# A change to a kernel

A Trainium2 kernel in Tile. Each change is traced through the code before it is run; then its result is given, and at the end why.

## The inputs

From the reference program:

~~~python
D_MODEL = 2048
BATCH = 1
SEQ = 256
DEPTH = 1
N_MIXERS = 4
MEM_LEN = 256
RMS_EPS = 1e-6
NEG = -1e30
BIG = 1e30
SSD_EXPAND = 2
SSD_D_INNER = SSD_EXPAND * D_MODEL
SSD_HEAD_DIM = 64
SSD_N_HEADS = SSD_D_INNER // SSD_HEAD_DIM
SSD_N_GROUPS = 8
SSD_HPG = SSD_N_HEADS // SSD_N_GROUPS
SSD_D_STATE = 128
SSD_CONV = 4
SSD_CHUNK = 128
SSD_CONV_DIM = SSD_D_INNER + 2 * SSD_N_GROUPS * SSD_D_STATE
SSD_IN_DIM = SSD_D_INNER + SSD_CONV_DIM + SSD_N_HEADS
NSA_HEAD_DIM = 128
NSA_N_HEADS = D_MODEL // NSA_HEAD_DIM
NSA_KV_GROUPS = 4
NSA_HPG = NSA_N_HEADS // NSA_KV_GROUPS
NSA_KV_DIM = NSA_KV_GROUPS * NSA_HEAD_DIM
NSA_CMP_BLOCK = 32
NSA_CMP_STRIDE = 16
NSA_CMP_HIDDEN = 256
NSA_SLC_BLOCK = 64
NSA_TOPK = 16
NSA_N_LOCAL = 2
NSA_WINDOW = 512
NSA_Q_BLOCK = 64
NSA_WIN_Q_BLOCK = 128
NSA_IN_DIM = NSA_N_HEADS * NSA_HEAD_DIM + 6 * NSA_KV_DIM + 3 * NSA_N_HEADS
SGU_CHUNK = 128
SGU_WIDTH = 2 * D_MODEL
SGU_GROUPS = 8
SGU_GROUP_DIM = SGU_WIDTH // SGU_GROUPS
XA_HEADS = 4
~~~

The reference program's inputs, by name, type and shape:

~~~text
x: float32 [1, 256, 2048]
mem: float32 [1, 256, 2048]
norm_pre: float32 [1, 3, 2048]
norm_post: float32 [1, 3, 2048]
norm_mem: float32 [1, 2048]
ssd_w_in: float32 [1, 2048, 10304]
ssd_conv_w: float32 [1, 4, 6144]
ssd_conv_b: float32 [1, 6144]
ssd_dt_bias: float32 [1, 64]
ssd_a_log: float32 [1, 64]
ssd_d: float32 [1, 64]
ssd_norm_g: float32 [1, 4096]
ssd_w_out: float32 [1, 4096, 2048]
nsa_w_in: float32 [0, 2048, 5168]
nsa_cmp_pos: float32 [0, 2, 32, 128]
nsa_cmp_w1: float32 [0, 2, 4096, 256]
nsa_cmp_w2: float32 [0, 2, 256, 128]
nsa_w_out: float32 [0, 2048, 2048]
sgu_w_in: float32 [0, 2048, 8192]
sgu_b_in: float32 [0, 8192]
sgu_ln_g: float32 [0, 4096]
sgu_w_spatial: float32 [0, 8, 128, 128]
sgu_b_spatial: float32 [0, 8, 128]
sgu_w_out: float32 [0, 4096, 2048]
pool_w_in: float32 [0, 2048, 2048]
pool_w_group: float32 [0, 4, 512, 512]
pool_scale: float32 [0, 4, 512]
pool_w_out: float32 [0, 2048, 2048]
xa_w_q: float32 [1, 2048, 512]
xa_w_kv: float32 [1, 2048, 1024]
xa_w_o: float32 [1, 512, 2048]
ffn_w_up: float32 [1, 2048, 11264]
ffn_conv_w: float32 [1, 3, 11264]
ffn_conv_b: float32 [1, 11264]
ffn_w_down: float32 [1, 5632, 2048]
~~~

## The kernel

This version passes the check below.

~~~python
from contextlib import ExitStack, nullcontext
import concourse.bass as bass
import concourse.tile as tile
from concourse import mybir
from concourse._compat import with_exitstack
F32 = mybir.dt.float32
FR = mybir.dt.float32r
I32 = mybir.dt.int32
AF = mybir.ActivationFunctionType
OP = mybir.AluOpType
T = 256
DM = 2048
KD = DM // 128
DI = 4096
NH = 64
NG = 8
NP = DI // 128
XH = 4
FH = 5632
NF = FH // 128
EPS = 1e-6
SETS = ((0, 15), (15, 30), (30, 44))
GS = 16
PV = {}
_o = 0
for _n, _w in (("pre", 3 * KD), ("post", 3 * KD), ("gmem", KD), ("cw", 48 * 4), ("cb", 48), ("ng", NP),
               ("dsk", NP), ("fw", 2 * NF * 3), ("fb", 2 * NF), ("dtb", 1)):
    PV[_n] = _o
    _o += _w
PVN = _o
RAW_BUFS, SPLIT_BUFS = 3, 4
class Slot:
    def __init__(self):
        self.lanes, self.pe, self.early, self.late, self.tail, self.opener = [], {}, [], [], [], None
@with_exitstack
def hybrid_layer_kernel(ctx, tc, xT, memT, pvd, alog, w_dt, w_in, w_kv, w_q, w_out, w_o, w_up, w_dn, out):
    nc = tc.nc
    V, S, P, PE = nc.vector, nc.scalar, nc.gpsimd, nc.tensor
    consts = ctx.enter_context(tc.tile_pool(name="consts", bufs=1))
    rawp = ctx.enter_context(tc.tile_pool(name="raw", bufs=RAW_BUFS))
    splitp = ctx.enter_context(tc.tile_pool(name="split", bufs=SPLIT_BUFS))
    psum = ctx.enter_context(tc.tile_pool(name="psum", bufs=1, space=bass.MemoryType.PSUM))
    dram = ctx.enter_context(tc.tile_pool(name="dram", bufs=1, space=bass.MemoryType.DRAM))
    pv = consts.tile([128, PVN], F32, name="pv")
    H = consts.tile([128, KD, 2 * T], FR, name="H")
    G = consts.tile([128, GS, 2 * T], FR, name="G")
    m = consts.tile([128, KD, T], F32, name="m")
    jp = consts.tile([128, 128], I32, name="jp")
    ident = consts.tile([128, 128], F32, name="ident")
    tri = consts.tile([128, 128], F32, name="tri")
    after = consts.tile([128, 128], F32, name="after")
    fold = consts.tile([128, 64], F32, name="fold")
    ones = consts.tile([128, 1], F32, name="ones")
    mhalf = consts.tile([128, 2], F32, name="mhalf")
    ry = consts.tile([128, 2], F32, name="ry")
    def col(name, j):
        return pv[:, PV[name] + j:PV[name] + j + 1]
    chunks, hi_t, lo_t, raw_t = [], {}, {}, {}
    state = {"dma": 0, "hi": 0, "lo": 0, "limit": 0}
    def issue_dma(c):
        src, n = chunks[c][:2]
        raw_t[c] = rawp.tile([128, 2048], F32, name="raw")
        nc.sync.dma_start(raw_t[c][:, :n], src)
    def dma_upto(c):
        while state["dma"] < min(c, len(chunks)):
            issue_dma(state["dma"])
            state["dma"] += 1
    def span(c, h):
        return h * 1024, min(chunks[c][1], (h + 1) * 1024)
    def split_hi(c, h):
        kind = chunks[c][2]
        if kind == "dt":
            if h == 0:
                hi = splitp.tile([128, 1024], FR, name="hi")
                lo = splitp.tile([128, 1024], FR, name="lo")
                hi_t[c, 0], lo_t[c, 0] = hi, lo
                r = raw_t[c][:, :1024].rearrange("p (k n) -> p k n", n=64)
                for t, q in ((hi, 0), (lo, 8)):
                    S.activation(t.rearrange("p (k a n) -> p k a n", a=2, n=64)[:, :, 0], r[:, q:q + 8], AF.Copy)
            return
        a, b = span(c, h)
        hi_t[c, h] = splitp.tile([128, 1024], FR, name="hi")
        S.activation(hi_t[c, h][:, :b - a], raw_t[c][:, a:b], AF.Copy)
    def split_lo(c, h):
        kind = chunks[c][2]
        if kind == "dt":
            if h == 0:
                r = raw_t[c][:, :1024].rearrange("p (k n) -> p k n", n=64)
                for t, q in ((hi_t[c, 0], 0), (lo_t[c, 0], 8)):
                    t4 = t.rearrange("p (k a n) -> p k a n", a=2, n=64)
                    V.tensor_tensor(t4[:, :, 1], r[:, q:q + 8], t4[:, :, 0].bitcast(F32), op=OP.subtract)
            return
        a, b = span(c, h)
        lo_t[c, h] = splitp.tile([128, 1024], FR, name="lo")
        V.tensor_tensor(lo_t[c, h][:, :b - a], raw_t[c][:, a:b], hi_t[c, h][:, :b - a].bitcast(F32),
                        op=OP.subtract)
    def hi_upto(e):
        while state["hi"] < min(e, 2 * len(chunks)):
            c, h = divmod(state["hi"], 2)
            dma_upto(c + 1)
            split_hi(c, h)
            state["hi"] += 1
    def split_upto(e):
        while state["lo"] < min(e, 2 * len(chunks)):
            c, h = divmod(state["lo"], 2)
            hi_upto(state["lo"] + 1)
            split_lo(c, h)
            state["lo"] += 1
            if h == 1:
                dma_upto(c + 1 + RAW_BUFS)
    def fill():
        if state["lo"] < state["hi"]:
            split_upto(state["lo"] + 1)
        hi_upto(min(state["hi"] + 1, state["limit"]))
        step()
    bg = []
    def step(n=1):
        while bg and n:
            if next(bg[0], bg) is bg:
                bg.pop(0)
            else:
                n -= 1
    def run(fn, *args):
        g = fn(*args)
        if hasattr(g, "__next__"):
            for _ in g:
                fill()
    def w_part(c, k, which):
        h, k = divmod(k, 8)
        return (hi_t if which == 0 else lo_t)[c, h][:, k * 128:(k + 1) * 128]
    slots = []
    def new_chunk(src, n, kind="w"):
        chunks.append((src, n, kind))
        return len(chunks) - 1
    def slot():
        slots.append(Slot())
        return len(slots) - 1
    hooked = {}
    def sl(i):
        return hooked.setdefault(i, Slot())
    def add_block(src, n, mov, post, lane_of=None):
        s = slot() if lane_of is None else lane_of
        c = new_chunk(src, n)
        slots[s].lanes.append((c, 0, mov, post, None))
        return s
    def mm3(ps, whi, wlo, xhi, xlo, start, stop):
        PE.matmul(ps, whi, xhi, start=start, stop=False)
        PE.matmul(ps, whi, xlo, start=False, stop=False)
        PE.matmul(ps, wlo, xhi, start=False, stop=stop)
    def hilo(dst, src, scale=None):
        hi, lo = dst
        if scale is None:
            S.activation(hi, src, AF.Copy)
            yield
            V.tensor_tensor(lo, src, hi.bitcast(F32), op=OP.subtract)
        else:
            S.activation(hi, src, AF.Copy, scale=scale)
            yield
            V.scalar_tensor_tensor(lo, src, scale, hi.bitcast(F32), op0=OP.mult, op1=OP.subtract)
    def now(g):
        for _ in g:
            pass
    def halves(t):
        return t[:, 0:T], t[:, T:2 * T]
    class Norm:
        def __init__(self, pool, dim, prior=None, keep=None, name="rb"):
            self.pool, self.dim, self.prior, self.keep, self.name, self.n = pool, dim, prior, keep, name, 0
        def add(self, sq, eng=None, last=False):
            if self.n == 0:
                self.accs = [sq]
            elif last:
                self.accs.append(sq)
            else:
                (eng or V).tensor_tensor(self.accs[0], self.accs[0], sq, op=OP.add)
            self.n += 1
        def split(self):
            self.accs = [self.accs[0][:, 0], self.accs[0][:, 1]]
        def pe1(self):
            ps = psum.tile([128, 512], F32, name="ms", bufs=2)
            for t in range(2):
                for i, a in enumerate(self.accs):
                    PE.matmul(ps[:, t:t + 1], a[:, t * 128:(t + 1) * 128], ones, start=(i == 0),
                              stop=(i == len(self.accs) - 1))
            v = self.pool.tile([128, 2], F32, name="nv", bufs=2)
            r = self.keep if self.keep is not None else self.pool.tile([128, 2], F32, name="nr", bufs=2)
            if self.prior is None:
                V.tensor_scalar(v, ps[:, 0:2], 1.0 / self.dim, EPS, op0=OP.mult, op1=OP.add)
            else:
                q = self.prior
                V.scalar_tensor_tensor(v, ps[:, 0:2], 1.0 / self.dim, q, op0=OP.mult, op1=OP.mult)
                V.tensor_tensor(v, v, q, op=OP.mult)
                V.tensor_scalar(v, v, EPS, None, op0=OP.add)
            P.tensor_tensor(r, v, mhalf, op=OP.pow)
            if self.prior is not None:
                P.tensor_tensor(r, r, self.prior, op=OP.mult)
            self.r = r
        def pe2(self, copy=True):
            ps = psum.tile([128, 512], F32, name="ms", bufs=2)
            for t in range(2):
                PE.transpose(ps[:, t * 128:(t + 1) * 128], self.r[:, t:t + 1].to_broadcast([128, 128]), ident)
            self.wide = ps[:, :T]
            if copy:
                self.rbc = self.pool.tile([128, T], F32, name=self.name, bufs=1 if self.name != "rb" else 2)
                V.tensor_copy(self.rbc, ps[:, :T])
    nc.scalar.dma_start(pv, pvd)
    P.iota(jp, pattern=[[1, 128]], base=0, channel_multiplier=-1)
    V.memset(ones, 1.0)
    V.memset(mhalf, -0.5)
    def make_consts():
        V.tensor_scalar(ident, jp, 0.0, None, op0=OP.is_equal)
        V.tensor_scalar(tri, jp, 0.0, None, op0=OP.is_ge)
        V.tensor_scalar(after, jp, 0.0, None, op0=OP.is_lt)
        V.tensor_tensor(fold, ident[:, 0:64], ident[:, 64:128], op=OP.add)
    phA = ExitStack()
    wA = phA.enter_context(tc.tile_pool(name="wA", bufs=1))
    B = {}
    movG = [G[:, k] for k in range(GS)]
    movH = [H[:, k] for k in range(KD)]
    x_norm = Norm(wA, DM, name="rx")
    def load_t(dst, src, j):
        nc.sync.dma_start(dst[:, 4 * j:4 * j + 4], src[:, 4 * j:4 * j + 4])
    def pair(k, t=None):
        return (m if t is None else t)[:, 2 * k:2 * k + 2]
    def x_sq(j):
        sq = wA.tile([128, 2, T], F32, name="rows" if j else "xacc", bufs=4 if j else 1)
        S.activation(sq, pair(j), AF.Square)
        x_norm.add(sq)
    def x_scaled(ps):
        t = wA.tile([128, T], F32, name="ev", bufs=2)
        V.tensor_tensor(t, ps[:, :T], x_norm.rbc, op=OP.mult)
        return t
    def behind(x):
        return tc.issue_after(x.ins) if x is not None else nullcontext()
    def x_h(j):
        def fn():
            for k in range(2 * j, 2 * j + 2):
                now(hilo(halves(H[:, k]), m[:, k], col("pre", k)))
        return fn
    def wide(rbc):
        return rbc[:, None, :].to_broadcast([128, 2, T])
    dtt = wA.tile([128, 2, NH], F32, name="dtt", bufs=1)
    acs = wA.tile([128, 2, NH], F32, name="acs", bufs=1)
    nrem = wA.tile([128, NH], F32, name="rem", bufs=1)
    nega = wA.tile([128, NH], F32, name="nega", bufs=1)
    rows_d = dram.tile([NH, T], F32, name="rows_d")
    def dt_mm(c):
        def fn(ps, k):
            w = (hi_t if k < 8 else lo_t)[c, 0][:, (k % 8) * 128:(k % 8 + 1) * 128]
            PE.matmul(ps[:, :T], w, H[:, k, 0:T], start=(k == 0), stop=False)
            PE.matmul(ps[:, :T], w, H[:, k, T:], start=False, stop=(k == KD - 1))
        return fn
    def dt_post(ps):
        t = wA.tile([128, T], F32, name="u", bufs=3)
        S.activation(t, x_scaled(ps), AF.Identity, bias=col("dtb", 0))
        B["dtT"] = t
    def dt2():
        ps = psum.tile([128, 512], F32, name="ms", bufs=2)
        for t in range(2):
            PE.matmul(ps[:, t * NH:(t + 1) * NH], B["dtT"][:, t * 128:(t + 1) * 128], fold, start=True, stop=True)
        n = 2 * NH
        w = wA.tile([128, 768], F32, name="dtw", bufs=1)
        x, a, e, z, z2, p = (w[:, i * n:(i + 1) * n] for i in range(6))
        S.activation(x, ps[:, :n], AF.Copy)
        S.activation(nega, nega, AF.Exp)
        yield
        V.scalar_tensor_tensor(a, x, -1.0, x, op0=OP.mult, op1=OP.min)
        S.activation(e, a, AF.Exp)
        yield
        V.tensor_scalar(a, e, 2.0, None, op0=OP.add)
        V.reciprocal(p, a)
        yield
        V.tensor_tensor(z, e, p, op=OP.mult)
        V.tensor_tensor(z2, z, z, op=OP.mult)
        yield
        V.tensor_scalar(p, z2, 2.0 / 15, None, op0=OP.mult)
        for i in (13, 11, 9, 7, 5, 3):
            V.scalar_tensor_tensor(p, p, 2.0 / i, z2, op0=OP.add, op1=OP.mult)
        V.scalar_tensor_tensor(p, p, 2.0, z, op0=OP.add, op1=OP.mult)
        yield
        dt = dtt.rearrange("p a b -> p (a b)")
        V.scalar_tensor_tensor(dt, x, 0.0, p, op0=OP.max, op1=OP.add)
        B["a"] = a
        for t in range(2):
            V.scalar_tensor_tensor(a[:, t * NH:(t + 1) * NH], dtt[:, t], -1.0, nega, op0=OP.mult, op1=OP.mult)
    def dt3():
        a = B["a"]
        ps = psum.tile([128, 512], F32, name="ms", bufs=2)
        for t in range(2):
            PE.matmul(ps[:, t * NH:(t + 1) * NH], tri, a[:, t * NH:(t + 1) * NH], start=True, stop=True)
        PE.matmul(ps[:, 2 * NH:3 * NH], after, a[:, :NH], start=True, stop=True)
        V.tensor_copy(acs.rearrange("p a b -> p (a b)"), ps[:, :2 * NH])
        S.activation(nrem, ps[:, 2 * NH:3 * NH], AF.Copy, scale=-1.0)
    def dt4():
        ps = psum.tile([128, 512], F32, name="ms", bufs=2)
        for t in range(2):
            PE.transpose(ps[0:64, t * 128:(t + 1) * 128], acs[:, t], ident)
        r = wA.tile([64, T], F32, name="rowt", bufs=1)
        S.activation(r, ps[0:64, :T], AF.Copy)
        nc.sync.dma_start(rows_d, r)
    ssd_norm = Norm(wA, DI, keep=ry)
    def conv(ps, blk, dst):
        u = wA.tile([128, T], F32, name="u", bufs=3)
        ps = x_scaled(ps)
        w = PV["cw"] + 4 * blk
        S.activation(u, ps[:, :T], AF.Identity, bias=col("cb", blk), scale=pv[:, w + 3:w + 4])
        yield
        for j in (2, 1, 0):
            d = 3 - j
            V.scalar_tensor_tensor(u[:, d:], ps[:, :T - d], pv[:, w + j:w + j + 1], u[:, d:],
                                   op0=OP.mult, op1=OP.add)
        S.activation(dst, u, AF.Silu)
    def bc_post(which, blk):
        def post(ps):
            t = wA.tile([128, T], F32, name="xsT", bufs=2)
            yield from conv(ps, blk, t)
            yield
            d = wA.tile([128, 2 * T], FR, name=which, bufs=1)
            yield from hilo(halves(d), t)
            B[which] = d
        return post
    def cb_mm(g):
        def fn():
            ps = psum.tile([128, 512], F32, name="ms", bufs=2)
            b, c = B["BT"], B["CT"]
            for st, (o, l0) in enumerate(((0, 0), (256, 128))):
                bh, bl = b[:, st * 128:(st + 1) * 128], b[:, T + st * 128:T + (st + 1) * 128]
                mm3(ps[:, o:o + T - l0], bh, bl, c[:, l0:T], c[:, T + l0:], True, True)
            cb = wA.tile([128, 3, 2, 128], F32, name="cbm", bufs=2)
            p3 = ps[:, :384].rearrange("p (a b) -> p a b", b=128)
            for h in range(2):
                V.tensor_tensor(cb[:, 0:3:2, h], p3[:, 0:3:2], tri[:, None, :].to_broadcast([128, 2, 128]), op=OP.mult)
                S.activation(cb[:, 1, h], p3[:, 1], AF.Copy)
            B["cb", g] = cb
        return fn
    def load_rows(i):
        def fn():
            r = wA.tile([128, 2, T], F32, name="rows", bufs=4)
            src = rows_d[2 * i:2 * i + 2]
            nc.sync.dma_start(r, bass.AP(tensor=src.tensor, offset=src.offset, ap=[[0, 128], [T, 2], [1, T]]))
            B["rows", i] = r
        return fn
    dec = wA.tile([128, 4, 768], F32, name="dec", bufs=1)
    def decay(i):
        def fn():
            r = B.pop(("rows", i))
            d4 = dec[:, i % 4].rearrange("p (a h l) -> p a h l", a=3, h=2)
            for h in range(2):
                j = 2 * i + h
                S.activation(d4[:, 0, h], r[:, h, 0:128], AF.Relu, bias=acs[:, 0, j:j + 1], scale=-1.0)
                S.activation(d4[:, 1, h], r[:, h, 128:], AF.Relu, bias=nrem[:, j:j + 1], scale=-1.0)
                S.activation(d4[:, 2, h], r[:, h, 128:], AF.Relu, bias=acs[:, 1, j:j + 1], scale=-1.0)
                yield
        return fn
    def decay_exp():
        S.activation(dec, dec, AF.Exp, scale=-1.0)
    def mk_m(i):
        def fn():
            d = dec[:, i % 4]
            cb = B["cb", i // 4].rearrange("p a h l -> p (a h l)")
            V.tensor_tensor(d, d, cb, op=OP.mult)
            mh = wA.tile([128, 768], FR, name="Mh", bufs=1)
            ml = wA.tile([128, 768], FR, name="Ml", bufs=1)
            yield from hilo((mh, ml), d)
            B["M", i] = (mh, ml)
        return fn
    def xs_post(i):
        def post(ps):
            t = wA.tile([128, T], F32, name="xsT", bufs=2)
            yield from conv(ps, i, t)
            B["xsT", i] = t
        return post
    def xs_tr(i):
        def fn():
            t = B["xsT", i]
            ps = psum.tile([128, 512], F32, name="pt", bufs=1)
            for j in range(2):
                PE.transpose(ps[:, j * 128:(j + 1) * 128], t[:, j * 128:(j + 1) * 128], ident)
            B["pt", i] = ps
        return fn
    def xdt(i):
        def fn():
            ps = B.pop(("pt", i))
            f = wA.tile([128, T], F32, name="xd", bufs=1)
            V.tensor_tensor(f.rearrange("p (a h c) -> p a h c", a=2, h=2),
                            ps[:, :T].rearrange("p (a h c) -> p a h c", a=2, h=2),
                            dtt[:, :, 2 * i:2 * i + 2, None].to_broadcast([128, 2, 2, 64]), op=OP.mult)
            d = wA.tile([128, 2 * T], FR, name="xdr", bufs=1)
            yield from hilo(halves(d), f)
            B["xd", i] = d
        return fn
    def y_mm(i):
        def fn():
            mh, ml = B.pop(("M", i))
            d = B.pop(("xd", i))
            ps = psum.tile([128, 512], F32, name="py", bufs=1)
            mm3(ps[:, :], d[:, 0:128], d[:, 256:384], mh[:, 0:512], ml[:, 0:512], True, False)
            mm3(ps[:, 256:512], d[:, 128:256], d[:, 384:512], mh[:, 512:768], ml[:, 512:768], False, True)
            B["y", i] = ps
        return fn
    def z_post(i):
        def post(ps):
            t = wA.tile([128, T], F32, name="sz", bufs=2)
            S.activation(t, x_scaled(ps), AF.Silu)
            B["sz", i] = t
        return post
    def y_post(i):
        def fn():
            y = B.pop(("y", i)).rearrange("p (a h l) -> p a h l", a=2, h=2)
            x = B.pop(("xsT", i)).rearrange("p (a l) -> p a l", a=2)
            sz = B.pop(("sz", i))
            t = wA.tile([128, T], F32, name="yt", bufs=1)
            t3 = t.rearrange("p (a l) -> p a l", a=2)
            for h in range(2):
                q = slice(64 * h, 64 * h + 64)
                V.scalar_tensor_tensor(t3[q], x[q], pv[q, PV["dsk"] + i:PV["dsk"] + i + 1], y[q, :, h],
                                       op0=OP.mult, op1=OP.add)
            V.tensor_tensor(t, t, sz, op=OP.mult)
            yield from hilo(halves(G[:, i % GS]), t, col("ng", i))
            sq = wA.tile([128, T], F32, name="sqy", bufs=2)
            S.activation(sq, t, AF.Square)
            yield
            ssd_norm.add(sq)
        return fn
    def hook(s, kind, fn, k=None):
        x = sl(s)
        if kind == "pe":
            x.pe.setdefault(k, []).append(fn)
        else:
            getattr(x, kind).append(fn)
    order = []
    for g in range(NG):
        order += [("C", g), ("B", g)]
        if g == 0:
            order.append(("dt", 0))
        if g == NG // 2:
            order += [("wo", j) for j in range(KD)]
        for i in range(4 * g, 4 * g + 4):
            order += [("x", i), ("z", i)]
    order += [("wo2", j) for j in range(KD)]
    def wout_post(half, j):
        def post(ps):
            if half == 0:
                S.activation(m[:, j], ps[:, :T], AF.Copy)
                return
            V.tensor_tensor(m[:, j], ps[:, :T], m[:, j], op=OP.add)
            for jj in (() if j < 2 else (0, 1, 2) if j == 2 else (j,)):
                sq = B["wB"].tile([128, T], F32, name="sqB" if jj else "accB", bufs=2 if jj else 1)
                S.activation(sq, m[:, jj], AF.Square)
                S.activation(m[:, jj], m[:, jj], AF.Copy, scale=col("post", jj))
                yield
                B["n1"].add(sq, last=jj == KD - 1)
        return post
    pos = {}
    for kind, i in order:
        pos[kind, i] = 0 if kind in ("B", "dt") and i == 0 else slot()
    def lane(s, src, n, mov, post):
        c = new_chunk(src, n)
        slots[s].lanes.append((c, 0, mov, post, None))
    blk_no = 0
    for kind, i in order:
        s = pos[kind, i]
        if kind in ("C", "B"):
            blk = 32 + (8 if kind == "C" else 0) + i
            lane(s, w_in[blk_no], 2048, movH, bc_post(kind + "T", blk))
            blk_no += 1
            if kind == "B":
                hook(s + 2, "pe", cb_mm(i), 2)
        elif kind == "dt":
            c_dt = new_chunk(w_dt, 1024, "dt")
            slots[s].lanes.append((c_dt, 0, movH, dt_post, dt_mm(c_dt)))
            hook(s + 1, "pe", dt2, 8)
            hook(s + 2, "pe", dt3, 4)
            hook(s + 2, "pe", dt4, 11)
        elif kind == "x":
            lane(s, w_in[blk_no], 2048, movH, xs_post(i))
            blk_no += 1
            d = 2 if i < 2 else 0
            if i == 0:
                for q in range(4):
                    hook(s + 2, "early", load_rows(q))
                    hook(s + 3, "early", decay(q))
                hook(s + 3, "early", decay_exp)
            elif i % 4 == 0:
                for q in range(4):
                    hook(max(3, s - 9 + 2 * q), "early", load_rows(i + q))
                    hook(s - 7 + 2 * q, "late", decay(i + q))
                hook(s - 1, "late", decay_exp)
            if i < 2:
                hook(s + 2, "pe", xs_tr(i), 4 if i == 0 else 12)
                hook(s + 2, "late", xdt(i))
                hook(s + 3 if i == 0 else s + 2, "late", mk_m(i))
                hook(s + 4 if i == 0 else s + 3, "pe", y_mm(i), 6 if i == 0 else 10)
                hook(s + 4 if i == 0 else s + 3, "late", y_post(i))
            elif i < NP - 1:
                hook(s + 2, "early", mk_m(i))
                hook(s + 2, "pe", xs_tr(i), 4)
                hook(s + 2, "late", xdt(i))
                hook(s + 3, "pe", y_mm(i), 6)
                hook(s + 3, "late", y_post(i))
            else:
                hook(s + 1, "pe", xs_tr(i), 14)
                hook(s + 1, "late", mk_m(i))
                hook(s + 1, "late", xdt(i))
                hook(s + 2, "pe", y_mm(i), 6)
                hook(s + 2, "pe", y_post(i), 7)
        elif kind == "z":
            lane(s, w_in[blk_no], 2048, movH, z_post(i))
            blk_no += 1
        else:
            half = 0 if kind == "wo" else 1
            lane(s, w_out[half * KD + i], 2048, movG, wout_post(half, i))
    w2_0 = pos["wo2", 0]
    def open_b():
        phA.close()
        wB = B["wB"] = ctx.enter_context(tc.tile_pool(name="wB", bufs=1))
        B["x"] = wB.tile([128, KD, T], F32, name="x", bufs=1)
        B["n1"] = Norm(wB, DM, prior=ry)
        B["nm"] = Norm(wB, DM, name="rmem")
        B["K"] = B["o"] = wB.tile([128, XH, 2 * T], FR, name="KT", bufs=1)
        B["V"] = wB.tile([128, XH, 2, 2, 128], FR, name="Vt", bufs=1)
        for j in range(4):
            load_t(B["x"], memT, j)
        bg.append(mem_job())
    def mem_job():
        wB = B["wB"]
        for j in range(KD // 2):
            x = pair(j, B["x"])
            for k in range(2):
                yield from hilo(halves(H[:, 2 * j + k]), x[:, k], col("gmem", 2 * j + k))
            sq = wB.tile([128, 2, T], F32, name="sq2" if j else "acc2", bufs=2 if j else 1)
            S.activation(sq, x, AF.Square)
            yield
            B["nm"].add(sq)
            if j % 2:
                load_t(B["x"], xT, j // 2)
        B["nm"].split()
    open_slot = w2_0 + 2
    hook(open_slot, "pe", ssd_norm.pe1, 0)
    sl(open_slot).opener = open_b
    hook(w2_0 + KD - 1, "late", lambda: step(10 ** 6))
    def res_pair(j, rbc, gpre, dst):
        x = pair(j, B["x"])
        with behind(B.get(("lo", gpre, j - 2))):
            V.tensor_tensor(pair(j), pair(j), wide(rbc), op=OP.mult)
        V.tensor_tensor(x, x, pair(j), op=OP.add)
        for k in range(2 * j, 2 * j + 2):
            hi, lo = halves(dst[:, k])
            g = col("pre", gpre * KD + k)
            S.activation(hi, B["x"][:, k], AF.Copy, scale=g)
            B["lo", gpre, j] = V.scalar_tensor_tensor(lo, B["x"][:, k], g, hi.bitcast(F32), op0=OP.mult,
                                                      op1=OP.subtract)
    def res_norm():
        n = Norm(B["wB"], DM)
        for j in range(KD // 2):
            sq = B["wB"].tile([128, 2, T], F32, name="acc2" if j == 0 else "sq2", bufs=2 if j else 1)
            S.activation(sq, pair(j, B["x"]), AF.Square)
            n.add(sq)
        n.split()
        return n
    def v_post(h):
        def post(ps):
            wB = B["wB"]
            t = wB.tile([128, T], F32, name="ev", bufs=2)
            V.tensor_tensor(t, ps[:, :T], B["nm"].rbc, op=OP.mult)
            B["vT", h] = t
        return post
    def k_post(h):
        def post(ps):
            t = B["wB"].tile([128, T], F32, name="ev", bufs=2)
            V.tensor_tensor(t, ps[:, :T], B["nm"].rbc, op=OP.mult)
            yield from hilo(halves(B["K"][:, h]), t)
        return post
    def v_tr(h):
        def fn():
            t = B.pop(("vT", h))
            ps = psum.tile([128, 512], F32, name="pt", bufs=1)
            for j in range(2):
                PE.transpose(ps[:, j * 128:(j + 1) * 128], t[:, j * 128:(j + 1) * 128], ident)
            p3 = ps[:, :T].rearrange("p (a b) -> p a b", b=128)
            yield from hilo((B["V"][:, h, 0], B["V"][:, h, 1]), p3)
        return fn
    def q_post(h):
        def post(ps):
            wB = B["wB"]
            t = wB.tile([128, T], F32, name="ev", bufs=2)
            V.tensor_tensor(t, ps[:, :T], B["n2"].rbc, op=OP.mult)
            q = wB.tile([128, 2 * T], FR, name="q", bufs=1)
            yield from hilo(halves(q), t)
            B["q", h] = q
        return post
    SC = 128 ** -0.5
    def s_mm(h):
        def fn():
            q = B.pop(("q", h))
            ps = psum.tile([128, 512], F32, name="py", bufs=1)
            for t in range(2):
                mm3(ps[:, t * T:(t + 1) * T], q[:, t * 128:(t + 1) * 128], q[:, T + t * 128:T + (t + 1) * 128],
                    B["K"][:, h, 0:T], B["K"][:, h, T:], True, True)
            B["s", h] = ps
        return fn
    def smax(h):
        def fn():
            wB = B["wB"]
            s3 = B.pop(("s", h)).rearrange("p (t k) -> p t k", t=2)
            mx = wB.tile([128, 2], F32, name="mx", bufs=2)
            sm = wB.tile([128, 2], F32, name="sm", bufs=2)
            yield
            V.tensor_reduce(mx, s3, axis=mybir.AxisListType.X, op=OP.max)
            V.tensor_scalar(mx, mx, -SC, None, op0=OP.mult)
            p = wB.tile([128, 2, T], F32, name="p", bufs=1)
            for t in range(2):
                S.activation(p[:, t], s3[:, t], AF.Exp, bias=mx[:, t:t + 1], scale=SC, accum_out=sm[:, t:t + 1])
            yield
            V.reciprocal(sm, sm)
            for t in range(2):
                V.tensor_scalar(p[:, t], p[:, t], sm[:, t:t + 1], None, op0=OP.mult)
            B["p", h] = p
        return fn
    def p_tr(h):
        def fn():
            p = B.pop(("p", h))
            wB = B["wB"]
            ps = psum.tile([128, 512], F32, name="ms", bufs=2)
            for mt in range(2):
                for t in range(2):
                    PE.transpose(ps[:, mt * T + t * 128:mt * T + (t + 1) * 128], p[:, t, mt * 128:(mt + 1) * 128],
                                 ident)
            pt = wB.tile([128, 2, 2 * T], FR, name="pT", bufs=1)
            yield from hilo((pt[:, 0], pt[:, 1]), ps)
            B["pT", h] = pt
        return fn
    def o_mm(h):
        def fn():
            pt = B.pop(("pT", h))
            v = B["V"]
            ps = psum.tile([128, 512], F32, name="pt", bufs=1)
            for mt in range(2):
                mm3(ps[:, :T], v[:, h, 0, mt], v[:, h, 1, mt], pt[:, 0, mt * T:(mt + 1) * T],
                    pt[:, 1, mt * T:(mt + 1) * T], mt == 0, mt == 1)
            B["op", h] = ps
        return fn
    def o_post(h):
        def fn():
            yield from hilo(halves(B["o"][:, h]), B.pop(("op", h))[:, :T])
        return fn
    at = {}
    for kind, h in (("k", 0), ("k", 1), ("k", 2), ("k", 3), ("v", 0), ("v", 1), ("q", 0), ("q", 1), ("q", 2), ("v", 2),
                    ("q", 3), ("v", 3)):
        if kind == "k":
            at[kind, h] = add_block(w_kv[h], 2048, movH, k_post(h))
        elif kind == "v":
            at[kind, h] = add_block(w_kv[XH + h], 2048, movH, v_post(h))
        else:
            at[kind, h] = add_block(w_q[h], 2048, movG, q_post(h))
    s_k0, s_q0, s_wo = at["k", 0], at["q", 0], at["v", 3] + 1
    hook(s_k0, "pe", lambda: B["nm"].pe1(), 2)
    hook(s_k0, "pe", lambda: B["n1"].pe1(), 6)
    hook(s_k0, "pe", lambda: B["nm"].pe2(), 7)
    hook(s_k0, "pe", lambda: B["n1"].pe2(), 12)
    def res1():
        for j in range(KD // 2):
            res_pair(j, B["n1"].rbc, 1, G)
        B["n2"] = res_norm()
    hook(s_k0, "late", res1)
    hook(s_q0, "pe", lambda: B["n2"].pe1(), 12)
    hook(s_q0, "pe", lambda: B["n2"].pe2(), 16)
    for h in range(XH):
        s = at["q", h]
        hook(s + 1, "pe", s_mm(h), 6)
        hook(s + 1, "late", smax(h))
        if h < XH - 1:
            hook(s + 2, "pe", p_tr(h), 8)
            hook(s + 3, "pe", o_mm(h), 4)
            hook(s + 3, "pe", o_post(h), 5)
        else:
            hook(s + 1, "tail", p_tr(h))
    for h in range(XH):
        hook(at["v", h] + 1, "pe", v_tr(h), 2)
    hook(s_wo, "pe", o_mm(XH - 1), 6)
    hook(s_wo, "pe", o_post(XH - 1), 7)
    def wo_post(j):
        def post(ps):
            wB = B["wB"]
            sq = wB.tile([128, T], F32, name="accB" if j == 0 else "sqB", bufs=2 if j else 1)
            if j == 0:
                B["n3"] = Norm(wB, DM)
            S.activation(sq, ps[:, :T], AF.Square)
            S.activation(m[:, j], ps[:, :T], AF.Copy, scale=col("post", KD + j))
            yield
            B["n3"].add(sq, last=j == KD - 1)
        return post
    class MovO:
        def __getitem__(self, k):
            return B["o"][:, k]
        def __len__(self):
            return XH
    for j in range(KD):
        if j % 4 == 0:
            c = new_chunk(w_o[j // 4], 2048)
        s = s_wo if 0 < j < 4 else slot()
        slots[s].lanes.append((c, 4 * (j % 4), MovO(), wo_post(j), None))
    def fconv(ps, blk, dst_name, silu):
        wB = B["wB"]
        t = wB.tile([128, T], F32, name="ev", bufs=2)
        V.tensor_tensor(t, ps[:, :T], B["n4"].rbc, op=OP.mult)
        u = wB.tile([128, T], F32, name="fu", bufs=2)
        w = PV["fw"] + 3 * blk
        S.activation(u, t, AF.Identity, bias=col("fb", blk), scale=pv[:, w + 2:w + 3])
        yield
        for j in (1, 0):
            d = 2 - j
            V.scalar_tensor_tensor(u[:, d:], t[:, :T - d], pv[:, w + j:w + j + 1], u[:, d:],
                                   op0=OP.mult, op1=OP.add)
        if silu:
            s = wB.tile([128, T], F32, name="sg", bufs=2)
            S.activation(s, u, AF.Silu)
            return s
        return u
    def gate_post(f):
        def post(ps):
            B["gate", f] = yield from fconv(ps, f, "sg", True)
        return post
    def val_post(f):
        def post(ps):
            u = yield from fconv(ps, NF + f, "uv", False)
            V.tensor_tensor(u, u, B.pop(("gate", f)), op=OP.mult)
            yield from hilo(halves(G[:, f % GS]), u)
        return post
    def dn_post(si, j):
        def post(ps):
            wB = B["wB"]
            if si == 0:
                S.activation(m[:, j], ps[:, :T], AF.Copy)
                return
            V.tensor_tensor(m[:, j], ps[:, :T], m[:, j], op=OP.add)
            if si == len(SETS) - 1:
                if j == 0:
                    B["n5"] = Norm(wB, DM)
                sq = wB.tile([128, T], F32, name="accB" if j == 0 else "sqB", bufs=2 if j else 1)
                S.activation(sq, m[:, j], AF.Square)
                S.activation(m[:, j], m[:, j], AF.Copy, scale=col("post", 2 * KD + j))
                yield
                B["n5"].add(sq, last=j == KD - 1)
        return post
    up_no = 0
    first_up = len(slots)
    def add_up(f):
        nonlocal up_no
        if f == 0:
            B["late"] = []
            s = add_block(w_up[up_no], 2048, movH, lambda ps: B["late"].append((gate_post(f), ps)))
            add_block(w_up[up_no + 1], 2048, movH, lambda ps: B["late"].append((val_post(f), ps)), lane_of=s)
        else:
            add_block(w_up[up_no], 2048, movH, gate_post(f))
            add_block(w_up[up_no + 1], 2048, movH, val_post(f))
        up_no += 2
    done = 0
    dn_no = 0
    for si, (f0, f1) in enumerate(SETS):
        while done < min(f1 + 1, NF):
            add_up(done)
            done += 1
        for j in range(KD):
            add_block(w_dn[si][j], (f1 - f0) * 128, [G[:, f % GS] for f in range(f0, f1)], dn_post(si, j))
    def chain3():
        B["n3"].pe1()
        B["n3"].pe2()
        for j in range(KD // 2):
            res_pair(j, B["n3"].rbc, 2, H)
        B["n4"] = res_norm()
    hook(first_up, "pe", chain3, 0)
    hook(first_up + 1, "pe", lambda: B["n4"].pe1(), 0)
    hook(first_up + 1, "pe", lambda: B["n4"].pe2(), 0)
    hook(first_up + 1, "pe", lambda: [run(p, ps) for p, ps in B["late"]][:0], 0)
    for c in (0, 1):
        raw_t[c] = rawp.tile([128, 2048], F32, name="raw")
        for h in range(2):
            hi_t[c, h] = splitp.tile([128, 1024], FR, name="hi")
            lo_t[c, h] = splitp.tile([128, 1024], FR, name="lo")
    raw_t[2] = rawp.tile([128, 2048], F32, name="raw")
    for j in range(4):
        load_t(m, xT, j)
        for c in (0, 1, 2):
            q = chunks[c][1] // 4
            nc.sync.dma_start(raw_t[c][:, q * j:q * (j + 1)], chunks[c][0][:, q * j:q * (j + 1)])
    nc.scalar.dma_start(nega, bass.AP(tensor=alog.tensor, offset=alog.offset, ap=[[0, 128], [1, NH]]))
    state.update(dma=3, hi=4, lo=4)
    make_consts()
    def w_first(j):
        for c in (0, 1):
            q = slice(512 * (j % 2), 512 * (j % 2) + 512)
            now(hilo((hi_t[c, j // 2][:, q], lo_t[c, j // 2][:, q]), raw_t[c][:, 512 * j:512 * (j + 1)]))
    for j in range(KD // 2):
        if j % 2 == 0:
            hook(0, "pe", lambda j=j: w_first(j // 2), 6 * j)
        hook(0, "pe", x_h(j), 6 * j)
        hook(0, "tail", lambda j=j: x_sq(j))
    hook(0, "tail", x_norm.split)
    hook(0, "tail", x_norm.pe1)
    hook(0, "tail", x_norm.pe2)
    prev = []
    for i, s in enumerate(slots):
        hk = sl(i)
        need = max(ln[0] for ln in s.lanes) + 1
        state["limit"] = 2 * min(ln[0] for ln in s.lanes) + SPLIT_BUFS
        if hk.opener:
            for ln, ps in prev:
                run(ln[3], ps)
            prev = []
            for fn in hk.pe.pop(0, []):
                run(fn)
            hk.opener()
        split_upto(max(2 * need, state["limit"]))
        for ln, ps in prev:
            if ln[3]:
                run(ln[3], ps)
        for fn in hk.early:
            run(fn)
        lanes = s.lanes
        nk = max([len(ln[2]) for ln in lanes], default=0)
        cnt = 0
        pss = [psum.tile([128, 512], F32, name="pj", bufs=4) for _ in lanes]
        hooks = dict(hk.pe)
        for k in range(nk):
            for ln, ps in zip(lanes, pss):
                for kk in sorted(hooks):
                    if kk <= cnt:
                        for fn in hooks.pop(kk):
                            run(fn)
                c, off, mov = ln[0], ln[1], ln[2]
                cnt += 1
                if ln[4]:
                    ln[4](ps, k)
                    continue
                x = mov[k]
                n = len(mov)
                mm3(ps[:, :T], w_part(c, off + k, 0), w_part(c, off + k, 1), x[:, 0:T], x[:, T:2 * T],
                    k == 0, k == n - 1)
        for kk in sorted(hooks):
            for fn in hooks[kk]:
                run(fn)
        prev = list(zip(lanes, pss))
        for fn in hk.late + hk.tail:
            run(fn)
    for ln, ps in prev:
        run(ln[3], ps)
    n5, wB = B["n5"], B["wB"]
    n5.pe1()
    n5.pe2(copy=False)
    for j in range(KD // 2):
        V.tensor_tensor(pair(j), pair(j), wide(n5.wide), op=OP.mult)
        V.tensor_tensor(pair(j), pair(j, B["x"]), pair(j), op=OP.add)
        nc.sync.dma_start(pair(j, out), pair(j))
def _layout(inp):
    import numpy as np
    a = {k: np.asarray(v) for k, v in inp.items()}
    def blocks(w, cols):
        k, n = w.shape
        return np.ascontiguousarray(w.reshape(k // 128, 128, n // cols, cols).transpose(2, 1, 0, 3))
    def vec(v):
        return np.asarray(v).reshape(-1, 128).T
    f = {}
    for n, v in (("xT", a["x"]), ("memT", a["mem"])):
        f[n] = np.ascontiguousarray(v[0].T.reshape(KD, 128, T).transpose(1, 0, 2))
    cw = a["ssd_conv_w"][0]
    fw = a["ffn_conv_w"][0]
    dtb = np.zeros((128, 1), np.float32)
    dtb[:NH, 0] = a["ssd_dt_bias"][0]
    f["pvd"] = np.ascontiguousarray(np.concatenate([
        vec(a["norm_pre"][0]), vec(a["norm_post"][0]), vec(a["norm_mem"][0]),
        cw.reshape(4, 48, 128).transpose(2, 1, 0).reshape(128, -1), vec(a["ssd_conv_b"][0]),
        vec(a["ssd_norm_g"][0]), vec(np.repeat(a["ssd_d"][0], 64)),
        fw.reshape(3, 2 * NF, 128).transpose(2, 1, 0).reshape(128, -1), vec(a["ffn_conv_b"][0]), dtb], axis=1))
    f["alog"] = np.ascontiguousarray(a["ssd_a_log"][0].reshape(1, NH))
    wi = a["ssd_w_in"][0]
    f["w_dt"] = blocks(wi[:, DI + 6144:], 64).reshape(128, -1)
    wb = blocks(wi[:, :DI + 6144], 128)
    order = []
    for g in range(NG):
        order += [64 + 8 + g, 64 + g]
        for i in range(4 * g, 4 * g + 4):
            order += [32 + i, i]
    f["w_in"] = wb[order].reshape(80, 128, 2048)
    f["w_kv"] = blocks(a["xa_w_kv"][0], 128).reshape(8, 128, 2048)
    f["w_q"] = blocks(a["xa_w_q"][0], 128).reshape(4, 128, 2048)
    wo = blocks(a["ssd_w_out"][0], 128).reshape(KD, 128, 2, KD, 128)
    f["w_out"] = np.ascontiguousarray(wo.transpose(2, 0, 1, 3, 4)).reshape(2 * KD, 128, 2048)
    w = blocks(a["xa_w_o"][0], 128).reshape(4, 4, 128, 4, 128)
    f["w_o"] = np.ascontiguousarray(w.transpose(0, 2, 1, 3, 4)).reshape(4, 128, 2048)
    wu = blocks(a["ffn_w_up"][0], 128).reshape(2, NF, 128, 2048)
    f["w_up"] = np.ascontiguousarray(wu.transpose(1, 0, 2, 3)).reshape(2 * NF, 128, 2048)
    wd = blocks(a["ffn_w_down"][0], 128)
    for i, (f0, f1) in enumerate(SETS):
        f[f"w_dn{i}"] = np.ascontiguousarray(wd[:, :, f0:f1]).reshape(KD, 128, (f1 - f0) * 128)
    return f
_INS = ["xT", "memT", "pvd", "alog", "w_dt", "w_in", "w_kv", "w_q", "w_out", "w_o", "w_up", "w_dn0", "w_dn1", "w_dn2"]
def kernel(**inputs):
    import numpy as _np
    import concourse.bacc as _bacc
    import concourse.tile as _tile
    from concourse import mybir as _mybir
    from concourse.bass_utils import run_bass_kernel_spmd as _run
    nc = _bacc.Bacc("TRN2", target_bir_lowering=False, num_devices=1)
    f = _layout(inputs)
    arrays, args = {}, {}
    for name in _INS:
        a = f[name]
        arrays[f"in_{name}_dram"] = a
        args[name] = nc.dram_tensor(f"in_{name}_dram", a.shape, _mybir.dt.from_np(a.dtype), kind="ExternalInput").ap()
    o = nc.dram_tensor("out_dram", (128, KD, T), _mybir.dt.float32, kind="ExternalOutput").ap()
    dn = [args.pop(f"w_dn{i}") for i in range(len(SETS))]
    with _tile.TileContext(nc, schedule_with_timeline_sim=True) as tc:
        hybrid_layer_kernel(tc, *[args[n] for n in _INS if n in args], dn, o)
    r = _run(nc, [arrays], core_ids=[0])
    got = r.results[0]["out_dram"]
    return _np.ascontiguousarray(got.transpose(2, 1, 0)).reshape(1, T, DM)
~~~

## The check

Each version is built for the chip and then run in the instruction-level simulator with its race detector on. The run must end, and the outputs must be finite and agree with the reference within bounds. A version can fail by a data race, a semaphore race, a deadlock, NaN or inf, wrong values, a read of memory that it has not written, or a refusal by the build. The simulator fills memory that was never written with NaN and refuses most reads of bytes that still belong to an earlier tile. Tile gives a tile its slot at its first write; tiles of one tag take their slots in the order in which the code first writes them, while other ready work may be reordered; a deadlock over slots is found when the kernel is built. The race detector takes semaphore waits and drains, with what follows from them, as order. Queue order serves between TensorE's matmuls and transposes, except in the row-tile case below; on another engine it does not order a compute instruction's write after an earlier compute instruction's read, whatever the distance. It also counts as data races, when nothing orders them, two engines on one PSUM bank and 32-partition quadrant, reads included; two matmuls from different row tiles of one tiling mode into one bank and quadrant; and two Pool instructions in which different Q7 cores both read or both write the same 16 partitions, the cores being counted from each operand's start partition. A wait on an engine's compute instruction covers its earlier compute instructions. Most reads of SBUF or PSUM bytes last written under another tensor's name are refused, padding included.

## Change 1, to the kernel above

~~~diff
--- before.py
+++ after.py
@@ -202,7 +202,7 @@
             if copy:
                 self.rbc = self.pool.tile([128, T], F32, name=self.name, bufs=1 if self.name != "rb" else 2)
                 V.tensor_copy(self.rbc, ps[:, :T])
-    nc.scalar.dma_start(pv, pvd)
+    nc.scalar.dma_start(pv[:, :PV["cw"]], pvd[:, :PV["cw"]])
     P.iota(jp, pattern=[[1, 128]], base=0, channel_multiplier=-1)
     V.memset(ones, 1.0)
     V.memset(mhalf, -0.5)
@@ -452,7 +452,7 @@
         return post
     pos = {}
     for kind, i in order:
-        pos[kind, i] = 0 if kind in ("B", "dt") and i == 0 else slot()
+        pos[kind, i] = 0 if kind == "B" and i == 0 else slot()
     def lane(s, src, n, mov, post):
         c = new_chunk(src, n)
         slots[s].lanes.append((c, 0, mov, post, None))
@@ -772,18 +772,19 @@
     hook(first_up + 1, "pe", lambda: B["n4"].pe1(), 0)
     hook(first_up + 1, "pe", lambda: B["n4"].pe2(), 0)
     hook(first_up + 1, "pe", lambda: [run(p, ps) for p, ps in B["late"]][:0], 0)
-    for c in (0, 1):
+    for c in (0, 1, 2):
         raw_t[c] = rawp.tile([128, 2048], F32, name="raw")
-        for h in range(2):
+    for h in range(2):
+        for c in (0, 1):
             hi_t[c, h] = splitp.tile([128, 1024], FR, name="hi")
             lo_t[c, h] = splitp.tile([128, 1024], FR, name="lo")
-    raw_t[2] = rawp.tile([128, 2048], F32, name="raw")
     for j in range(4):
         load_t(m, xT, j)
-        for c in (0, 1, 2):
-            q = chunks[c][1] // 4
-            nc.sync.dma_start(raw_t[c][:, q * j:q * (j + 1)], chunks[c][0][:, q * j:q * (j + 1)])
-    nc.scalar.dma_start(nega, bass.AP(tensor=alog.tensor, offset=alog.offset, ap=[[0, 128], [1, NH]]))
+        for c in (0, 1):
+            nc.sync.dma_start(raw_t[c][:, 512 * j:512 * (j + 1)], chunks[c][0][:, 512 * j:512 * (j + 1)])
+    nc.sync.dma_start(raw_t[2][:, :1024], chunks[2][0])
+    nc.sync.dma_start(pv[:, PV["cw"]:], pvd[:, PV["cw"]:])
+    nc.sync.dma_start(nega, bass.AP(tensor=alog.tensor, offset=alog.offset, ap=[[0, 128], [1, NH]]))
     state.update(dma=3, hi=4, lo=4)
     make_consts()
     def w_first(j):
@@ -792,8 +793,8 @@
             now(hilo((hi_t[c, j // 2][:, q], lo_t[c, j // 2][:, q]), raw_t[c][:, 512 * j:512 * (j + 1)]))
     for j in range(KD // 2):
         if j % 2 == 0:
-            hook(0, "pe", lambda j=j: w_first(j // 2), 6 * j)
-        hook(0, "pe", x_h(j), 6 * j)
+            hook(0, "pe", lambda j=j: w_first(j // 2), 4 * j)
+        hook(0, "pe", x_h(j), 4 * j)
         hook(0, "tail", lambda j=j: x_sq(j))
     hook(0, "tail", x_norm.split)
     hook(0, "tail", x_norm.pe1)
~~~

### Trace

1. The diff, hunk by hunk.
 - `nc.scalar.dma_start(pv[:, :PV["cw"]], ...)`: only the first columns of `pv` are loaded at the start, on the scalar queue.
 - `pos`: `("dt", 0)` no longer shares slot 0 and takes its own slot. Every later slot index moves by one.
 - Prologue tiles: `raw` tiles 0, 1 and 2 are created together. `hi`/`lo` tiles are created h outer, c inner.
 - Prologue loads: chunks 0 and 1 in quarters of 512 columns, then `raw_t[2]`, `pv[:, PV["cw"]:]` and `nega`, all on the sync queue.
 - Slot 0 hooks: the positions of `w_first` and `x_h` go from `6 * j` to `4 * j`.

2. Does the split of `pv` leave a gap? `PV["cw"]` = 48 + 48 + 16 = 112. The two loads cover columns 0 to 111 and 112 to the end. Slot 0 reads only `col("pre", k)`, k below 16, from the first part. The conv weights, `cb` and `dtb` lie in the second part, and their readers come later in the program than that DMA, so Tile puts a wait between them. Closed by the line `nc.sync.dma_start(pv[:, PV["cw"]:], pvd[:, PV["cw"]:])`.

3. Are `raw` and `hi`/`lo` still written in a consistent order? `w_first(0)` writes (0,0) and (1,0), `w_first(1)` the second halves of those same tiles, and `w_first(2)` opens (0,1) and (1,1). That is the new order of creation, with four tiles in four slots. `raw_t[0]` and `raw_t[1]` get 4 × 512 = 2048 columns. `raw_t[2]` gets 1024, the length of the dt chunk. `state.update(dma=3, hi=4, lo=4)` still matches: three chunks requested, four halves split. Closed.

4. Do the `4 * j` hooks precede their matmuls? Slot 0 now has two lanes, so `cnt` = 2k when lane 0 reaches k. `x_h(j)` writes H[2j] and H[2j+1], first read at k = 2j, where `cnt` = 4j, and `kk <= cnt` fires before that matmul. For j = 2, `w_first(1)` fires at 8, k = 4, just where columns 512 onward are first read. For j = 6, `w_first(3)` fires at 24, k = 12. The last, `x_h(7)`, fires at 28, k = 14, below the total of 32. Closed by the loop over `sorted(hooks)` in front of the `mm3`.

5. Does dt work alone in slot 1? `limit` = 2·2 + 4 = 8, so `split_upto(8)` splits chunks 2 and 3. `split_hi` and `split_lo` on chunk 2 fill `hi_t[2, 0]` and `lo_t[2, 0]`, which `dt_mm` reads. `dt_post` runs as a `prev` post at the start of slot 2. It uses `x_norm.rbc`, written in the tail of slot 0. `dt2`, hooked at slot 2 position 8, then finds `B["dtT"]`. Closed.

6. The new slot numbers, counted from `order`: C0 and B0 = 0, dt = 1, x0 = 2, z0 = 3, x1 = 4, z1 = 5, x2 = 6, z2 = 7, x3 = 8, z3 = 9, C1 = 10, B1 = 11, x4 = 12. For dt, s = 1, so `dt2` is in slot 2 at 8, `dt3` in slot 3 at 4, and `dt4` in slot 3 at 11.

7. x0 has s = 2. `load_rows(0..3)` go to slot 4 early and `decay(0..3)` with `decay_exp` to slot 5 early. `dt4` in slot 3 comes before them. `xdt(0)` in slot 4 late follows `dt2`, and `mk_m(0)` in slot 5 late follows the `cb_mm(0)` of slot 2. `y_mm(0)` is in slot 6 at 6. `mk_m(1)` is in slot 6 late and `y_mm(1)` in slot 7 at 10. Apart from `cb_mm(0)`, which stays in slot 2, these moved together and keep their distances.

8. One placement carries an absolute number: `hook(max(3, s - 9 + 2 * q), "early", load_rows(i + q))`. For i = 4 the old s was 11, giving slots 3, 4, 6, 8, while `dt4` stood in slot 2 at 11. With s = 12 the slots are 3, 5, 7, 9. Is slot 3 early still after the write of `rows_d`? The slot loop runs `for fn in hk.early: run(fn)` before it enters `for k in range(nk)`, and `dt4` is a pe hook of slot 3 at 11. So `load_rows(4)` is issued before `dt4`.

9. What does that read touch? `src = rows_d[2 * i:2 * i + 2]` with i = 4 is rows 8 and 9, and the DMA copies them into a `rows` tile. The only writer of `rows_d` is `nc.sync.dma_start(rows_d, r)` in `dt4`, which now comes later in the program. Could Tile order the write first? Tile derives dependencies from the traced order. Here the later write is a write after a read, so at most it waits for the load. `acs`, the source of those rows, is not computed either: `dt3` runs in slot 3 at 4. `rows_d` has received no bytes when `load_rows(4)` reads it, on any schedule that honours the traced order.

10. Does the value matter? `decay(4)` is in slot s - 7 = 5 late and pops `B["rows", 4]`. It feeds `S.activation(d4[:, 0, h], r[:, h, 0:128], AF.Relu, ...)`, and `mk_m(4)` and `y_mm(4)` use the result. The load is not dead. The DRAM holds the NaN fill if the access is allowed to proceed, so at the latest the damage would appear as NaN.

11. Does the tag `rows` (four slots) deadlock first? Among the row loads its write order is now rows 4, 0, 1, 2, 3. The fifth, `rows` 3, needs a freed slot. `decay(0)`, in slot 5 early, needs only rows 0, `acs` and `nrem`, and frees rows 0. With slots drawn from a free pool, rows 3 takes that one. Were reuse in strict rotation, rows 3 would wait for `decay(4)`, which overwrites `dec[:, 0]` behind `decay_exp`, which needs rows 3: a cycle. The allocator is described as a free pool, so this stays a secondary possibility.

12. Remaining groups: for i = 8, s = 22, so the earliest row load is in slot 13, well after `dt4`. The hooks of `wo2` and the cross-attention derive from `pos`, `at` and `len(slots)`, and move together. PSUM tags are unchanged; slot 0 takes two `pj` tiles where it took three. Nothing further turns up.

13. Weighing: the parameter split, prologue loads and hook spacing close. The floor of 3 in `max(3, s - 9 + 2 * q)` was tied to `dt4` being in slot 2. With dt in its own slot, `load_rows(4)` reads `rows_d` before anything has been written there, certain on every schedule. NaN is the follow-on result if the read is let through, and a slot deadlock is merely possible. The forecast is a failure by a read of memory never written.

Verdict before the run: it reads memory that it has not written, or goes out of bounds (chance of passing: 3 in 100).

### Result

The version produced NaN or inf.

~~~text
NonfiniteError: rows_d_92 has 65536 nan elements, 100%
~~~

## Trying a fix

Steps 8 and 9 name this fault: `load_rows(4)`, in slot 3, reads `rows_d` before `dt4` writes it. The message's 65536 is 128 × 2 × 256, the elements that this load reads. The floor must move with `dt4`, to 4.

~~~diff
--- before.py
+++ after.py
@@ -483,5 +483,5 @@
             elif i % 4 == 0:
                 for q in range(4):
-                    hook(max(3, s - 9 + 2 * q), "early", load_rows(i + q))
+                    hook(max(4, s - 9 + 2 * q), "early", load_rows(i + q))
                     hook(s - 7 + 2 * q, "late", decay(i + q))
                 hook(s - 1, "late", decay_exp)
~~~

Rows 4 to 7 now load in slots 4, 5, 7 and 9, after `dt4` in slot 3. In slot 4 the load of rows 4 follows rows 0 to 3, so the fifth `rows` tile waits for `decay(0)` in slot 5. The passing version had the same sequence one slot earlier, and `decay(0)` needs nothing from that fifth load. Later groups do not reach the floor. What remains is a fault hidden behind the NaN in the split prologue. Chance of passing: 91 in 100.

The patched version passed the check.

The run confirms the cure in the simulator; the patched version was not run on a chip. The load of rows 4 now follows `dt4`, one slot later, so it gives up only the earlier start that was the fault. As fifth of the loads it also waits for a freed `rows` slot, as it did in the passing version. A floor taken from the slot of `dt` would also do: `pos["dt", 0] + 3` is 4. The prologue hunks passed with the rest, but no run tested any of them alone.

## Why change 1 failed

Tile orders conflicting accesses as the code traces them, so a write to the same bytes that comes later in the program can only follow the read; the check's NaN fill then shows the gap. Before the change `dt4` ran in slot 2, and the floor of 3 protected the load. A chip would be harmed: by the code, leftover DRAM bytes would reach `decay(4)` and give wrong decays for heads 8 and 9 (not run).

The trace in hindsight. The cause was right, but the predicted kind of report was not. Steps 8 and 9 decided it, and their slot numbers hold on a recount.

Step 13 forecast "a failure by a read of memory never written": the check reported NaN in `rows_d`, the result that step 10 foresaw and step 13 ranked as follow-on.

Step 11's doubt, a slot cycle under rotation, rested on a guess about the allocator. The run got past the build, so no such deadlock was found. The patched version lacks that order: loads 0 to 3 and then 4 stand in slot 4, before any `decay`. Its pass leaves the closures on the prologue, `pv` and `4 * j` standing in the simulator.

To carry over. When a change inserts a slot into a schedule whose hooks are relative, recompute each absolute bound such as `max(3, ...)` against the producer's new slot, and compare early hooks with pe hooks inside the same slot.
